# A change to a kernel

A Trainium2 kernel in Tile. Each change is traced through the code before it is run; then its result is given, and at the end why.

## The inputs

From the reference program:

~~~python
D_MODEL = 1024
BATCH = 1
SEQ = 1024
DEPTH = 2
HEAD_DIM = 64
N_HEADS = 4
GROUP_W = N_HEADS * HEAD_DIM
N_GROUPS = 4
D_MIX = N_GROUPS * GROUP_W
ROPE_THETA = 10000.0
ATT_BLOCK = 128
NEG = -1e30
LN_EPS = 1e-5
A_KV_HEADS = 2
A_WINDOW = 128
B_CONV = 4
B_CHUNK = 128
B_FBIAS_LO = 3.0
B_FBIAS_HI = 6.0
C_CHUNK = 64
C_EPS = 1e-6
CMP_LEN = 32
CMP_STRIDE = 16
SLC_LEN = 64
N_SEL = 8
NSA_WINDOW = 512
SLC_QBLOCK = 32
FORCE_SCORE = 1e6
DN_ALPHA = (2.0 * DEPTH) ** 0.25
DN_BETA = (8.0 * DEPTH) ** -0.25
SPLITS = (
    ('a_q', GROUP_W), ('a_k', A_KV_HEADS * HEAD_DIM), ('a_v', A_KV_HEADS * HEAD_DIM), ('a_z', GROUP_W),
    ('b_qk', 2 * GROUP_W), ('b_v', GROUP_W), ('b_if', 2 * N_HEADS), ('b_o', GROUP_W), ('b_z', GROUP_W),
    ('c_q', GROUP_W), ('c_f', GROUP_W), ('c_i', GROUP_W), ('c_z', GROUP_W),
    ('d_q', GROUP_W), ('d_kv', 6 * HEAD_DIM), ('d_g', 3 * N_HEADS), ('d_z', GROUP_W),
)
N_COLS = sum(size for _, size in SPLITS)
def setup_inputs(seed: int = 0) -> dict:
    key = jax.random.key(seed)
    ks = jax.random.split(key, 17)
    f32 = jnp.float32
    nrm = lambda k, shape, s: s * jax.random.normal(k, shape, f32)
    x = jax.random.normal(ks[0], (BATCH, SEQ, D_MODEL), f32)
    ln0_g = 1.0 + nrm(ks[1], (D_MODEL,), 0.02)
    ln0_b = nrm(ks[2], (D_MODEL,), 0.02)
    w_in = nrm(ks[3], (DEPTH, D_MODEL, N_COLS), D_MODEL ** -0.5)
    off_f = _col_offset('b_if') + N_HEADS
    b_in = nrm(ks[4], (DEPTH, N_COLS), 0.02)
    b_in = b_in.at[:, off_f:off_f + N_HEADS].add(jnp.linspace(B_FBIAS_LO, B_FBIAS_HI, N_HEADS, dtype=f32))
    a_sinks = nrm(ks[5], (DEPTH, N_HEADS), 0.5)
    b_conv_w = nrm(ks[6], (DEPTH, B_CONV, 2 * GROUP_W), B_CONV ** -0.5)
    b_conv_b = nrm(ks[7], (DEPTH, 2 * GROUP_W), 0.02)
    c_lb = nrm(ks[8], (DEPTH, GROUP_W), 0.5)
    c_norm_g = 1.0 + nrm(ks[9], (DEPTH, GROUP_W), 0.02)
    d_cmp_pe = nrm(ks[10], (DEPTH, 2, CMP_LEN, HEAD_DIM), 0.02)
    d_cmp_w1 = nrm(ks[11], (DEPTH, 2, CMP_LEN * HEAD_DIM, HEAD_DIM), (CMP_LEN * HEAD_DIM) ** -0.5)
    d_cmp_w2 = nrm(ks[12], (DEPTH, 2, HEAD_DIM, HEAD_DIM), HEAD_DIM ** -0.5)
    w_out = nrm(ks[13], (DEPTH, D_MIX, D_MODEL), DN_BETA * D_MIX ** -0.5)
    ln_g = 1.0 + nrm(ks[14], (DEPTH, D_MODEL), 0.02)
    ln_b = nrm(ks[15], (DEPTH, D_MODEL), 0.02)
    return {'x': x, 'ln0_g': ln0_g, 'ln0_b': ln0_b, 'w_in': w_in, 'b_in': b_in, 'a_sinks': a_sinks,
            'b_conv_w': b_conv_w, 'b_conv_b': b_conv_b, 'c_lb': c_lb, 'c_norm_g': c_norm_g,
            'd_cmp_pe': d_cmp_pe, 'd_cmp_w1': d_cmp_w1, 'd_cmp_w2': d_cmp_w2, 'w_out': w_out,
            'ln_g': ln_g, 'ln_b': ln_b}
def setup_inputs(seed=0):
    import zlib
    import numpy as np
    out = dict(_drawn_inputs(seed))
    spreads = {}
    factors = {'a_sinks': 8.0,
     'b_conv_b': 8.0,
     'c_lb': 6.222,
     'c_norm_g': 8.0,
     'd_cmp_pe': 8.0,
     'd_cmp_w1': 3.998}
    for name, (base, spread) in spreads.items():
        noise = np.random.default_rng([zlib.crc32(name.encode()), seed]).standard_normal(out[name].shape)
        drawn = base * np.exp(spread * noise) if base else spread * noise
        out[name] = jnp.asarray(drawn.astype(out[name].dtype))
    for name, factor in factors.items():
        out[name] = (out[name] * factor).astype(out[name].dtype)
    return out
~~~

## The kernel

This version passes the check below. Parts that the changes do not touch are left out, as marked.

~~~python
import math
from contextlib import ExitStack
import numpy as np
import concourse.bass as bass
import concourse.tile as tile
from concourse import mybir
from concourse._compat import with_exitstack
F32 = mybir.dt.float32
F32R = mybir.dt.float32r
BF16 = mybir.dt.bfloat16
I8 = mybir.dt.int8
AF = mybir.ActivationFunctionType
OP = mybir.AluOpType
AX = mybir.AxisListType
PSUM = bass.MemoryType.PSUM
T, D, DEPTH = 1024, 1024, 2
# ... lines 17 to 23 stand in the diff
LN_EPS = 1e-5
C_EPS = 1e-6
ALPHA = (2.0 * DEPTH) ** 0.25
# ... lines 27 to 76 left out
def consts():
# ... lines 78 to 97 left out
    cur = t // 64
    forced = (j == 0) | (j == cur) | (j == cur - 1)
    keep = np.where(forced | (j > cur), 0.0, 1.0)
    add = np.where(j > cur, NEG, np.where(forced, 1e6, 0.0))
# ... lines 102 to 110 left out
    sel = np.zeros((128, 4, 128), np.float32)
# ... lines 112 to 115 left out
def bc(ap, n, axis):
    dims = [list(x) for x in ap.ap]
    dims.insert(1 + axis, [0, n])
    return bass.AP(tensor=ap.tensor, offset=ap.offset, ap=dims)
# ... lines 120 to 122 left out
def tile_hybrid(ctx, tc, I, out, dbg=None, depth=DEPTH):
    nc = tc.nc
    V, S, G, PE, SY = nc.vector, nc.scalar, nc.gpsimd, nc.tensor, nc.sync
    def f(ap):
        return ap.bitcast(F32)
    const = ctx.enter_context(tc.tile_pool(name="const", bufs=1))
    fix = ctx.enter_context(tc.tile_pool(name="fix", bufs=1))
    wp = ctx.enter_context(tc.tile_pool(name="wp", bufs=2))
    sm = ctx.enter_context(tc.tile_pool(name="sm", bufs=1))
    mp = ctx.enter_context(tc.tile_pool(name="mp", bufs=1))
    pj = ctx.enter_context(tc.tile_pool(name="pj", bufs=2, space=PSUM))
    psS = ctx.enter_context(tc.tile_pool(name="psS", bufs=3, space=PSUM))
# ... lines 135 to 149 stand in the diff
        st = sm.tile([128, 2, 6], F32, tag="st", name="st", bufs=2)
        for j in range(2):
            V.bn_stats(out=st[:, j, :], in_=x_t[:, j * 512:(j + 1) * 512])
        mv = sm.tile([128, 2], F32, tag="mv", name="mv", bufs=2)
        V.bn_aggr(out=mv, in_=st)
        ve = sm.tile([128, 4], F32, tag="ve", name="ve", bufs=2)
        V.tensor_scalar(ve[:, 0:1], mv[:, 1:2], LN_EPS, None, op0=OP.add)
        S.activation(out=ve[:, 1:2], in_=ve[:, 0:1], func=AF.Ln)
        S.activation(out=ve[:, 2:3], in_=ve[:, 1:2], func=AF.Exp, scale=-0.5)
        V.tensor_tensor(ve[:, 1:2], ve[:, 2:3], ve[:, 2:3], op=OP.mult)
        V.tensor_tensor(ve[:, 1:2], ve[:, 1:2], ve[:, 0:1], op=OP.mult)
        V.tensor_scalar(ve[:, 1:2], ve[:, 1:2], -0.5, 1.5, op0=OP.mult, op1=OP.add)
        V.tensor_tensor(ve[:, 3:4], ve[:, 1:2], ve[:, 2:3], op=OP.mult)
        V.scalar_tensor_tensor(x_t, x_t, mv[:, 0:1], gb[0], op0=OP.subtract, op1=OP.mult)
        V.scalar_tensor_tensor(x_t, x_t, ve[:, 3:4], gb[1], op0=OP.mult, op1=OP.add)
    def load_gb(g, b, tag=None):
        if tag is not None:
            gb2 = mp.tile([128, 2, D], F32, tag=tag, name="gb2")
            gb = [gb2[:, 0, :], gb2[:, 1, :]]
        else:
            gb = [mp.tile([128, D], F32, tag="P", name="gb", bufs=PB) for _ in range(2)]
# ... lines 171 to 200 stand in the diff
            ps = pj.tile([128, 512], F32, tag="pj", name="ps_t")
            for i in range(4):
                PE.transpose(ps[:, i * 128:(i + 1) * 128], h_t[:, (4 * j + i) * 128:(4 * j + i + 1) * 128], ident)
# ... lines 204 to 207 left out
            V.tensor_tensor(lo, p3, f(hi), op=OP.subtract)
    def load_piece(src, n):
        w = wp.tile([128, 2, 2, 276], F32R, tag="W", name="w_split", bufs=WB)
        wr = wp.tile([128, 2, 276], F32, tag="wraw", name="w_raw", bufs=2)
        hi, lo, w3 = w[:, 0, :, :n], w[:, 1, :, :n], wr[:, :, :n]
        SY.dma_start(w3, src.rearrange("p (k n) -> p k n", k=2))
        S.copy(out=hi, in_=w3)
        G.tensor_tensor(lo, w3, f(hi), op=OP.subtract)
        return hi, lo
    def load_in(l, ch):
# ... lines 218 to 229 stand in the diff
                b = hT['lo'][:, k, t * 128:(t + 1) * 128]
                hi, lo = W[k // 2][0][:, k % 2, :], W[k // 2][1][:, k % 2, :]
                PE.matmul(ps[:, :n], a, hi, start=(k == 0), stop=False)
                PE.matmul(ps[:, :n], a, lo, start=False, stop=False)
                PE.matmul(ps[:, :n], b, hi, start=False, stop=(k == 7))
            evac(t, ps[:, :n], bias)
    def proj_feat(l, ch, evac):
        n = len(CHUNKS[ch])
        W = load_in(l, ch)
        for m in range(n // 128):
            ps = pj.tile([128, 512], F32, tag="pj", name="ps_f")
            for k in range(8):
                a = W[k // 2][0][:, k % 2, m * 128:(m + 1) * 128]
                b = W[k // 2][1][:, k % 2, m * 128:(m + 1) * 128]
# ... lines 244 to 248 left out
            evac(m, ps)
    def sigmoid_to(e, src, nb):
        S.activation(out=e, in_=src, func=AF.Exp, scale=-1.0, bias=nb)
# ... lines 252 to 258 stand in the diff
                        bc(ctab, 2 * H, 0), op=OP.mult)
# ... lines 260 to 267 stand in the diff
        for h in range(H):
            PE.transpose(ps[:, h, :P], src[:, h, :], ident[:P, :P])
        S.copy(out=dst[0:64], in_=ps[:, :H, :w])
        if extra is not None:
# ... lines 272 to 286 stand in the diff
        nk = i + 1 - k0
        n0 = nk if nk <= 4 else (nk + 1) // 2
        cuts = [(0, n0 * 128)] + ([(n0 * 128, nk * 128)] if n0 < nk else [])
        lo_mask = win and (i - k0) * 128 == win
        stt = sm.tile([128, 4, 2, 4], F32, tag="stt", name="stt", bufs=3)
        P = []
        for c, (a, b) in enumerate(cuts):
            n = b - a
            hb = 4 if n <= 128 else 2 if n <= 256 else 1
            Pc = [mp.tile([128, 2, 512], F32, tag="P", name="P", bufs=PB) for _ in range(2)]
            P.append(Pc)
            for h0 in range(0, NH, hb):
                Sp = psS.tile([128, 512], F32, tag="S", name="S_ps")[:, :hb * n].rearrange("p (h k) -> p h k", h=hb)
# ... lines 300 to 338 left out
        for c, (a, b) in enumerate(cuts):
            for h in SCALE_ORDER:
                p_ = P[c][h // 2][:, h % 2, :b - a]
# ... lines 342 to 346 left out
    def values(sc, Vt, O, first, last):
        k0, cuts, P = sc
        nk = cuts[-1][1] // 128
        for c, (a, b) in enumerate(cuts):
            for kb in range(a // 128, b // 128):
                ps = psT.tile([128, 4, 128], F32, tag="T", name="ps_pt")
                for h in range(NH):
                    PE.transpose(ps[:, h, :], P[c][h // 2][:, h % 2, kb * 128 - a:kb * 128 - a + 128], ident)
                PT = mp.tile([128, 4, 128], F32, tag="PT", name="PT", bufs=PTB)
# ... lines 356 to 363 left out
    lay, hd = {}, {}
    def groups(stage):
        l, hf = stage // 2, stage % 2
        T0 = NTH * hf
# ... lines 368 to 372 left out
        fb = lay['fb']
        gi = sm.tile([128, NTH, 20], F32, tag="gi", name="gi")
        def pb(ch, m):
            j = FB[ch] + m
            return fb[:, 0, j:j + 1], fb[:, 1, j:j + 1]
        def new_y():
            return mp.tile([128, 2, 2, TH], F32R, tag="Y", name="Y")
        def y_split(Y, t, yf):
            y3 = yf.rearrange("p (a b) -> p a b", a=2)
# ... lines 382 to 390 stand in the diff
                        hi, lo = W[2 * c2 + j]
                        o_ = ps[:, j * 256:(j + 1) * 256]
                        for k in range(2):
                            a = Y[:, 0, k, t * 128:(t + 1) * 128]
                            b = Y[:, 1, k, t * 128:(t + 1) * 128]
                            PE.matmul(o_, a, hi[:, k, :], start=(k == 0 and j == 0), stop=False)
                            PE.matmul(o_, a, lo[:, k, :], start=False, stop=False)
                            PE.matmul(o_, b, hi[:, k, :], start=False, stop=(k == 1 and j == 1))
                    a_ = acc[:, t, c2 * 512:(c2 + 1) * 512]
                    if first:
                        V.scalar_tensor_tensor(a_, a_, ALPHA, ps, op0=OP.mult, op1=OP.add)
                    else:
                        V.tensor_tensor(a_, a_, ps, op=OP.add)
            if dbg is not None and l == 0:
                yb = mp.tile([128, 2, TH], F32, tag="P", name="dbg_y", bufs=PB)
                V.tensor_tensor(yb, f(Y[:, 0]), f(Y[:, 1]), op=OP.add)
                SY.dma_start(dbg[hf, :, 2 * grp:2 * grp + 2, :], yb)
        def proj_silu(ch, Z, scale=None):
            def ev(m, ps):
# ... lines 410 to 412 left out
                if scale is not None:
                    V.tensor_scalar(z, z, scale(m), None, op0=OP.mult)
                V.scalar_tensor_tensor(z, ps, b, z, op0=OP.add, op1=OP.mult)
            proj_feat(l, ch, ev)
        def new_z(nm):
            return mp.tile([128, 2, TH], F32, tag="Z", name=nm)
        def ev_q(dst):
            def ev(t, ps, bias):
# ... lines 421 to 427 stand in the diff
                kt = sm.tile([128, 2, 64], F32, tag="qt", name="kt")
                V.tensor_tensor(kt.rearrange("p a b -> p (a b)"), ps[:, 0:128], bias[:, 0:128], op=OP.add)
                V.tensor_tensor(Vt[:, T1 + t].rearrange("p a b -> p (a b)"), ps[:, 128:256], bias[:, 128:256], op=OP.add)
                if rest is not None:
                    V.tensor_tensor(rest[:, t, :], ps[:, 256:276], bias[:, 256:276], op=OP.add)
                kr = sm.tile([128, 2, 64], F32, tag="kr", name="kr")
                rope(kr, kt, 2, cos[:, T0 + t, :], sin[:, T0 + t, :])
                c_ = slice((T1 + t) * 128, (T1 + t + 1) * 128)
                stack_k(kr, dst[:, 0:2, c_], 128, 128, extra=None if extra is None else extra[0:64, c_])
            return ev
        def group_D():
# ... lines 439 to 448 stand in the diff
                    h_t = mp.tile([128, D], F32, tag="P", name="h_t", bufs=PB)
                    SY.dma_start(h_t, I['x'][(T0 + t) * 128:(T0 + t + 1) * 128, :] if l == 0 else hd[hf][t])
                if l == 0:
                    norm(h_t, gb)
                    if hf == 1:
                        SY.dma_start(hd[1][t], h_t)
                to_feature(h_t, t)
            if hf == 0:
                lay['Vd'] = mp.tile([128, NT, 2, 64], F32, tag="Vd", name="Vd")
                lay['KD'] = mp.tile([128, 3, T], F32R, tag="KD", name="KD")
                G.dma_start(lay['KD'][64:80, 2, :], I['onehot'])
                lay['vc'] = sm.tile([64, 64], F32, tag="vc", name="vc")
                G.memset(lay['vc'], 0.0)
# ... lines 462 to 474 stand in the diff
            if hf == 1:
                for z, rows in enumerate(kv_rows):
                    G.tensor_copy(XT[rows, z, 0:16], xtail[rows])
            def ev_dx(m, ps):
                b, nb = pb('dx', 0)
                for z, rows in enumerate(kv_rows):
                    S.activation(out=XT[rows, z, 16:528], in_=ps[rows], func=AF.Identity, bias=b[rows])
                    if hf == 0:
                        G.tensor_copy(xtail[rows], XT[rows, z, 512:528])
# ... lines 484 to 487 left out
            w1 = [mp.tile([128, 16, 64], F32, tag="P", name="w1", bufs=PB) for _ in range(2)]
# ... lines 489 to 493 left out
            Hps = psO.tile([128, 256], F32, tag="O", name="Hps")
# ... lines 495 to 498 left out
            hb = sm.tile([128, 1], F32, tag="hb", name="hb")
# ... lines 500 to 502 left out
            hs = sm.tile([128, 32], F32, tag="hs", name="hs")
            sigmoid_to(hs, hx, 0.0)
            V.tensor_tensor(hx, hx, hs, op=OP.mult)
            c_ps = [psS.tile([32, 64], F32, tag="S", name="c_ps") for _ in range(2)]
            for z in range(2):
                PE.matmul(c_ps[z][0:nb_, :], hx[64 * z:64 * z + 64, 0:nb_], w2[64 * z:64 * z + 64, :], start=True, stop=True)
            V.tensor_copy(vc[32 * hf:32 * hf + nb_, :], c_ps[1][0:nb_, :])
            kc = sm.tile([32, 2, 64], F32, tag="Ad", name="kc")
            G.memset(kc, 0.0)
# ... lines 512 to 519 stand in the diff
            yield 'mix'
            if stage > 0:
                for t in range(NTH):
                    SY.dma_start(acc[:, t, :], hd[hf][t])
            def front(t):
                i = T0 + t
                A1, A2 = stack_q(qd[:, t, :])
                Sc = psS.tile([128, 512], F32, tag="S", name="Sc")
                Sc3 = Sc[:, :4 * nc_].rearrange("p (h n) -> p h n", h=4)
# ... lines 529 to 535 left out
                P3 = Pc[:, :, :nc_]
# ... lines 537 to 544 left out
                if hf == 1:
# ... lines 546 to 553 left out
                    V.tensor_tensor(im[:, 0, :], im[:, 0, :], impk[:, t, 0, :], op=OP.mult)
                    V.tensor_tensor(im[:, 0, :], im[:, 0, :], impk[:, t, 1, :], op=OP.add)
                    V.max(out=im[:, 1, 0:8], in_=im[:, 0, :])
# ... lines 557 to 563 stand in the diff
                return A1, A2, Pc, im, win
            def middle(t, fr):
                A1, A2, Pc, im, win = fr
                if hf == 1:
                    mt = psT.tile([128, 128], F32, tag="T", name="mt")
                    PE.transpose(mt[0:16, :], im[:, 3, :], ident)
                    V.tensor_copy(A2[64:80], bc(mt[0:16, :], 4, 0))
                slc = scores(T0 + t, 0, A1, A2, lambda h, a, b: KD[:, 0, a:b], KD[0:80, 2, :] if hf else None,
                             gs[:, t, :, 1], 0)
                pcT = psT.tile([64, 4, 128], F32, tag="T", name="pcT")
                for h in range(NH):
                    PE.transpose(pcT[0:nc_, h, :], Pc[:, h, :nc_], ident)
                PcT = mp.tile([128, 4, 128], F32, tag="PT", name="PcT", bufs=PTB)
                S.copy(out=PcT[0:nc_], in_=pcT[0:nc_])
                O = psO.tile([128, 256], F32, tag="O", name="O")
# ... lines 579 to 584 left out
            for t in range(NTH):
                slc, O = middle(t, fr)
# ... lines 587 to 592 left out
                yf = sm.tile([128, 256], F32, tag="yf", name="yf", bufs=2)
# ... lines 594 to 598 left out
        def group_C():
            Vc = mp.tile([128, NTH, 256], F32, tag="Vrec", name="Vc")
# ... lines 601 to 623 left out
            KQ = mp.tile([128, 2, NTH, 2, 128], F32, tag="KQ", name="KQ")
# ... lines 625 to 649 left out
                E = [mp.tile([128, 4, 256], F32, tag="P", name="E", bufs=PB) for _ in range(2)]
# ... lines 651 to 677 left out
                    SAB = [psS.tile([128, 4, 2, 64], F32, tag="S", name="S_ab") for _ in range(2)]
# ... lines 679 to 710 left out
            for c in range(NTH):
# ... lines 712 to 715 left out
                O = psO.tile([128, 256], F32, tag="O", name="Oc")
                for ct in range(2):
                    for hh in range(2):
                        h = 2 * ct + hh
                        rows = slice(64 * hh, 64 * hh + 64)
# ... lines 721 to 724 left out
                if i < NT - 1:
                    kt_ps = psT.tile([128, 256], F32, tag="T", name="kt_ps")
# ... lines 727 to 730 left out
                    s_ps = psT.tile([128, 2, 64], F32, tag="T", name="s_ps")
# ... lines 732 to 742 left out
                sq = sm.tile([128, 256], F32, tag="sq", name="sq")
                S.activation(out=sq, in_=O, func=AF.Square)
                ms = psT.tile([128, 256], F32, tag="T", name="ms")
                for hh in range(2):
                    rows = slice(64 * hh, 64 * hh + 64)
# ... lines 748 to 754 left out
                yf = sm.tile([128, 256], F32, tag="yf", name="yfc", bufs=2)
# ... lines 756 to 760 left out
        def group_A():
            if hf == 0:
                lay['Va'] = mp.tile([128, NTH + 1, 2, 64], F32, tag="Va", name="Va")
                lay['KA'] = mp.tile([128, 2, TH + 128], F32R, tag="KA", name="KA")
                lay['sk'] = sm.tile([128, 2, NH], F32, tag="sk", name="sk")
                SY.dma_start(lay['sk'][:, 0, :], row_bc(I['sinks'][l]))
                V.tensor_scalar(lay['sk'][:, 1, :], lay['sk'][:, 0, :], -1.0, None, op0=OP.mult)
            Va, KA, sk = lay['Va'], lay['KA'], lay['sk']
            if hf == 1:
                G.tensor_copy(Va[:, 0], Va[:, NTH])
# ... lines 771 to 777 stand in the diff
            yield 'mix'
            def front(t):
                i = T0 + t
                A1, A2 = stack_q(qa[:, t, :])
                k0 = max(0, i - 1)
                return scores(i, k0, A1, A2,
                              lambda h, a, b: KA[:, h // 2, 128 * (k0 - T0 + 1) + a:128 * (k0 - T0 + 1) + b], None,
                              None, 128, sink=sk)
            fr = front(0)
            for t in range(NTH):
# ... lines 788 to 790 left out
                O = psO.tile([128, 256], F32, tag="O", name="Oa")
                values(sc, lambda kb, g: Va[:, kb - T0 + 1, g, :], O, True, True)
# ... lines 793 to 795 left out
                yf = sm.tile([128, 256], F32, tag="yf", name="yfa", bufs=2)
                V.tensor_tensor(yf.rearrange("p (a b) -> p a b", a=2), O.rearrange("p (a b) -> p a b", a=2),
                                Za[:, :, t * 128:(t + 1) * 128], op=OP.mult)
                y_split(Y, t, yf)
# ... lines 800 to 807 stand in the diff
                lay['cw'] = sm.tile([128, 4, 5], F32, tag="cw", name="cw")
# ... lines 809 to 815 stand in the diff
                def ev(m, ps):
                    j = base + m
                    b, nb = pb('bq' if base == 0 else 'bk', m)
                    if m == 0:
                        lay['xc'] = mp.tile([128, 2, 3 + TH], F32, tag="ca", name="xc")
                    xc = lay['xc'][:, m, :]
                    G.tensor_copy(xc[:, 0:3], ctail[:, j, :])
                    S.activation(out=xc[:, 3:], in_=ps, func=AF.Identity, bias=b)
                    if hf == 0:
# ... lines 825 to 837 left out
            lf = mp.tile([128, 4, 128], F32, tag="PT", name="lf", bufs=PTB)
# ... lines 839 to 847 left out
            r_ps = psT.tile([128, 2, 128], F32, tag="T", name="r_ps")
            for z in range(2):
                PE.transpose(r_ps[:, z, :], lf[:, z, :], ident)
            R = mp.tile([128, 4, 128], F32, tag="A2", name="R", bufs=AB)
            rB, rU, rM, rE = (R[:, z, :] for z in range(4))
# ... lines 853 to 855 left out
            V.tensor_tensor_scan(rM, rU, rU, NEG, op0=OP.max, op1=OP.max)
            V.memset(rk, 0.0)
            if hf == 1:
                V.tensor_copy(rk[0:4, 0:1], mcar[0:4, :])
            for c in range(NTH):
                p_ = slice(32 * c, 32 * c + 4)
                dst = rk[32 * c + 32:32 * c + 36, 0:1] if c < NTH - 1 else mcar[0:4, :]
                V.tensor_scalar(dst, rM[p_, 127:128], rk[p_, 0:1], rB[p_, 127:128], op0=OP.max, op1=OP.add)
            V.tensor_scalar(rM, rM, rk[:, 0:1], None, op0=OP.max)
# ... lines 865 to 874 stand in the diff
                i = T0 + c
                cs_ = slice(c * 128, (c + 1) * 128)
                p_ = slice(32 * c, 32 * c + 4)
                SW = [psS.tile([128, 512], F32, tag="S", name="SW") for _ in range(2)]
                for hh in range(2):
                    PE.matmul(SW[hh][:, 0:256].rearrange("p (h t) -> p h t", h=2), identb, bc(masks[:, 2, :], 2, 0),
                              start=True, stop=False)
                    for ct in range(2):
                        h = 2 * ct + hh
                        PE.matmul(SW[hh][:, ct * 128:(ct + 1) * 128], sel[p_, h * 128:(h + 1) * 128], rM[p_, :],
                                  start=False, stop=(ct == 1))
                for ct in range(2):
                    for hh in range(2):
                        rows = slice(64 * hh, 64 * hh + 64)
                        PE.matmul(SW[hh][:, 256 + ct * 128:256 + (ct + 1) * 128], QK[rows, 2 + ct, cs_], QK[rows, ct, cs_],
                                  start=True, stop=True)
# ... lines 891 to 936 stand in the diff
                    sb = mp.tile([128, 2, TH], F32, tag="ca", name="sb")
                    def ev_bo(m, ps):
                        b, nb = pb('bo', m)
                        s = sb[:, m, :]
                        sigmoid_to(s, ps, nb)
# ... lines 942 to 948 stand in the diff
                        PE.transpose(kt_ps[:, p * 128:(p + 1) * 128], QK[:, 2 + p, cs_], ident)
# ... lines 950 to 975 stand in the diff
            if next(g_) == 'mix':
                return True
        return False
    todo = (g_ for stage in range(2 * depth) for g_ in groups(stage))
    cur = next(todo)
    projections(cur, 99)
    while cur is not None:
        ahead = next(todo, None)
        done = ahead is None
        for t in range(NTH):
            next(cur)
            if not done:
                done = projections(ahead, PER_TILE if t < NTH - 1 else 99)
        next(cur, None)
        cur = ahead
def prep(inputs):
    g = {k: np.asarray(v) for k, v in inputs.items()}
    L = g['w_in'].shape[0]
    a = {}
    a['x'] = np.ascontiguousarray(g['x'].reshape(T, D))
    a['ln0_g'], a['ln0_b'], a['ln_g'], a['ln_b'] = g['ln0_g'], g['ln0_b'], g['ln_g'], g['ln_b']
# ... lines 997 to 999 left out
    a['b_col'] = np.concatenate([g['b_in'][:, CHUNKS[ch]].reshape(L, -1, 128).transpose(0, 2, 1) for ch in FEAT], -1)
    wo = g['w_out'][:, Y_ROWS, :].reshape(L, 4, 2, 128, 4, 256)
# ... lines 1002 to 1016 left out
def build(arrays, depth=DEPTH, debug=False):
    import concourse.bacc as _bacc
    nc = _bacc.Bacc("TRN2", target_bir_lowering=False, num_devices=1)
    I = {k: nc.dram_tensor(f"in_{k}", v.shape, mybir.dt.from_np(v.dtype), kind="ExternalInput").ap()
# ... lines 1021 to 1024 left out
        tile_hybrid(tc, I, out, dbg=dbg, depth=depth)
# ... lines 1026 to 1032 left out
~~~

## The check

Each version is built for the chip and then run in the instruction-level simulator with its race detector on. The run must end, and the outputs must be finite and agree with the reference within bounds. A version can fail by a data race, a semaphore race, a deadlock, NaN or inf, wrong values, a read of memory that it has not written, or a refusal by the build. The simulator fills memory that was never written with NaN and refuses most reads of bytes that still belong to an earlier tile. Tile gives a tile its slot at its first write; tiles of one tag take their slots in the order in which the code first writes them, while other ready work may be reordered; a deadlock over slots is found when the kernel is built. The race detector takes semaphore waits and drains, with what follows from them, as order. Queue order serves between TensorE's matmuls and transposes, except in the row-tile case below; on another engine it does not order a compute instruction's write after an earlier compute instruction's read, whatever the distance. It also counts as data races, when nothing orders them, two engines on one PSUM bank and 32-partition quadrant, reads included; two matmuls from different row tiles of one tiling mode into one bank and quadrant; and two Pool instructions in which different Q7 cores both read or both write the same 16 partitions, the cores being counted from each operand's start partition. A wait on an engine's compute instruction covers its earlier compute instructions. Most reads of SBUF or PSUM bytes last written under another tensor's name are refused, padding included.

## Change 1, to the kernel above

~~~diff
--- before.py
+++ after.py
@@ -17,7 +17,7 @@
 NT = T // 128
 TH = T // 2
 NTH = NT // 2
-WB, AB, PB, PTB, PER_TILE = 5, 2, 7, 4, 1
+WB, AB, PB, PTB, PER_TILE = 6, 2, 6, 3, 1
 SCALE_ORDER, SCALE_ACT = (1, 0, 3, 2), (1, 3)
 HD, NH = 64, 4
 NEG = -1e30
@@ -135,15 +135,14 @@
     psT = ctx.enter_context(tc.tile_pool(name="psT", bufs=2, space=PSUM))
     dram = ctx.enter_context(tc.tile_pool(name="dram", bufs=2, space=bass.MemoryType.DRAM))
     psO = ctx.enter_context(tc.tile_pool(name="psO", bufs=1, space=PSUM))
-    def cload(name, shape, dt=F32):
-        t_ = const.tile(shape, dt, name=name + "_sb")
-        SY.dma_start(t_, I[name])
+    def cload(name, shape, q=SY):
+        t_ = const.tile(shape, F32, name=name + "_sb")
+        q.dma_start(t_, I[name])
         return t_
     def row_bc(src):
         return bass.AP(tensor=src.tensor, offset=src.offset, ap=[[0, 128], [1, src.shape[-1]]])
     acc = fix.tile([128, NTH, D], F32, tag="acc", name="acc")
-    for t in range(NTH):
-        SY.dma_start(acc[:, t, :], I['x'][t * 128:(t + 1) * 128, :])
+    SY.dma_start(acc[:, 0, :], I['x'][0:128, :])
     ident = cload('ident', [128, 128])
     S.preload_act_table_set("natural_log_exp_and_others")
     def norm(x_t, gb):
@@ -171,30 +170,33 @@
         SY.dma_start(gb[0], row_bc(g))
         SY.dma_start(gb[1], row_bc(b))
         return gb
+    gb0 = load_gb(I['ln0_g'], I['ln0_b'])
+    for t in range(1, NTH):
+        S.dma_start(acc[:, t, :], I['x'][t * 128:(t + 1) * 128, :])
+    cos = cload('cos', [128, NT, 32], S)
+    sin = cload('sin', [128, NT, 32], S)
     masks = const.tile([128, 3, 128], BF16, name="masks_bf")
     cmask = const.tile([128, NT, 64], BF16, name="cmask_bf")
     identb = const.tile([128, 128], BF16, name="ident_bf")
-    m_ = mp.tile([128, 512], F32, tag="P", name="m_", bufs=PB)
-    SY.dma_start(m_[:, :384], I['masks'].rearrange("p a b -> p (a b)"))
-    V.tensor_copy(masks.rearrange("p a b -> p (a b)"), m_[:, :384])
-    m_ = mp.tile([128, 512], F32, tag="P", name="m_", bufs=PB)
-    SY.dma_start(m_, I['cmask'].rearrange("p a b -> p (a b)"))
-    V.tensor_copy(cmask.rearrange("p a b -> p (a b)"), m_)
-    V.tensor_copy(identb, ident)
-    rowok = cload('rowok', [128, 1])
-    cos = cload('cos', [128, NT, 32])
-    sin = cload('sin', [128, NT, 32])
-    rope_e = cload('rope_e', [32, 2, 64])
-    impk = cload('impk', [128, NTH, 2, 16])
+    rowok = const.tile([128, 1], F32, name="rowok_sb")
+    rope_e = const.tile([32, 2, 64], F32, name="rope_e_sb")
+    impk = const.tile([128, NTH, 2, 16], F32, name="impk_sb")
     lvm = const.tile([128, 7, 64], I8, name="lvm_i8")
-    m_ = mp.tile([128, 512], F32, tag="P", name="m_", bufs=PB)
-    SY.dma_start(m_[:, :448], I['lvm'])
-    V.tensor_copy(lvm.rearrange("p a b -> p (a b)"), m_[:, :448])
-    sel = cload('sel', [128, 512])
+    sel = const.tile([128, 512], F32, name="sel_sb")
     ones = const.tile([128, 128], F32, name="ones")
-    V.memset(ones, 1.0)
+    G.memset(ones, 1.0)
     c_eps = const.tile([128, 1], F32, name="c_eps")
-    V.memset(c_eps, C_EPS)
+    G.memset(c_eps, C_EPS)
+    G.tensor_copy(identb, ident)
+    def load_consts():
+        for name, dst in (('masks', masks), ('cmask', cmask), ('lvm', lvm)):
+            d2 = dst.rearrange("p a b -> p (a b)")
+            n = d2.shape[1]
+            m_ = mp.tile([128, 512], F32, tag="P", name="m_", bufs=PB)
+            SY.dma_start(m_[:, :n], I[name] if name == 'lvm' else I[name].rearrange("p a b -> p (a b)"))
+            G.tensor_copy(d2, m_[:, :n])
+        for name, dst in (('rowok', rowok), ('rope_e', rope_e), ('impk', impk), ('sel', sel)):
+            SY.dma_start(dst, I[name])
     hT = {}
     def to_feature(h_t, t):
         for j in range(2):
@@ -218,12 +220,14 @@
         n = len(CHUNKS[ch])
         o = 8 * CH_OFF[ch]
         return [load_piece(I['w_in'][l, :, o + 2 * q_ * n:o + 2 * (q_ + 1) * n], n) for q_ in range(4)]
-    def proj_tok(l, ch, evac):
+    def proj_tok(l, ch, evac, before=None):
         n = len(CHUNKS[ch])
         W = load_in(l, ch)
         bias = wp.tile([128, 276], F32, tag="bias", name="bias")
         SY.dma_start(bias[:, :n], row_bc(I['b_row'][l, CH_OFF[ch]:CH_OFF[ch] + n]))
         for t in range(NTH):
+            if before is not None:
+                before(t)
             ps = pj.tile([128, 512], F32, tag="pj", name="ps_p")
             for k in range(8):
                 a = hT['hi'][:, k, t * 128:(t + 1) * 128]
@@ -252,7 +256,7 @@
         V.tensor_scalar(e, e, BIG, None, op0=OP.min)
         S.activation(out=e, in_=e, func=AF.Ln, bias=1.0)
         S.activation(out=e, in_=e, func=AF.Exp, scale=-1.0)
-    def rope(dst, src, H, ctab, stab, P=128):
+    def rope(dst, src, H, ctab, stab, P=128, twice=False):
         t1 = sm.tile([128, 4, 64], F32, tag="rp1", name="rp1")[:P, :H]
         t2 = sm.tile([128, 4, 64], F32, tag="rp2", name="rp2")[:P, :H]
         G.tensor_tensor(t1.rearrange("p h (z d) -> p (h z) d", z=2), src.rearrange("p h (z d) -> p (h z) d", z=2),
@@ -260,8 +264,10 @@
         sb = bc(stab, H, 0)
         G.tensor_tensor(t2[:, :, 0:32], src[:, :, 32:64], sb, op=OP.mult)
         G.tensor_tensor(t2[:, :, 32:64], src[:, :, 0:32], sb, op=OP.mult)
-        G.tensor_tensor(dst[:, :, 0:32], t1[:, :, 0:32], t2[:, :, 0:32], op=OP.subtract)
-        G.tensor_tensor(dst[:, :, 32:64], t1[:, :, 32:64], t2[:, :, 32:64], op=OP.add)
+        if twice:
+            t1, t2 = bc(t1, 2, 1), bc(t2, 2, 1)
+        G.tensor_tensor(dst[..., 0:32], t1[..., 0:32], t2[..., 0:32], op=OP.subtract)
+        G.tensor_tensor(dst[..., 32:64], t1[..., 32:64], t2[..., 32:64], op=OP.add)
     def stack_k(src, dst, P, w, extra=None):
         H = src.shape[1]
         ps = psT.tile([64, 4, 128], F32, tag="T", name="ps_k")
@@ -272,15 +278,14 @@
             S.copy(out=extra, in_=ps[:, 0, :w])
         V.tensor_tensor(dst[64:128], ps[:, :H, :w], f(dst[0:64]), op=OP.subtract)
     def stack_q(q_t):
-        ps = psT.tile([64, 512], F32, tag="T", name="ps_q")
+        ps = psT.tile([128, 512], F32, tag="T", name="ps_q")
         for h in range(NH):
-            PE.transpose(ps[:, h * 128:(h + 1) * 128], q_t[:, 64 * h:64 * h + 64], ident)
+            PE.transpose(ps[:, h * 128:(h + 1) * 128], q_t[:, 128 * h:128 * h + 128], ident)
         A1 = mp.tile([128, 4, 128], F32R, tag="A1", name="A1", bufs=AB)
         A2 = mp.tile([80, 4, 128], F32R, tag="A2", name="A2", bufs=AB)
         a1 = A1.rearrange("p a b -> p (a b)")
-        S.activation(out=a1[0:64], in_=ps, func=AF.Copy, scale=HD ** -0.5)
-        V.tensor_scalar(a1[64:128], ps, HD ** -0.5, None, op0=OP.mult)
-        V.scalar_tensor_tensor(A2[0:64].rearrange("p a b -> p (a b)"), ps, HD ** -0.5, f(a1[0:64]),
+        S.activation(out=a1, in_=ps, func=AF.Copy, scale=HD ** -0.5)
+        V.scalar_tensor_tensor(A2[0:64].rearrange("p a b -> p (a b)"), ps[0:64], HD ** -0.5, f(a1[0:64]),
                                op0=OP.mult, op1=OP.subtract)
         return A1, A2
     def scores(i, k0, A1, A2, kcols, Kblk, weigh, win, sink=None):
@@ -382,9 +387,11 @@
             hi = Y[:, 0, :, t * 128:(t + 1) * 128]
             S.copy(out=hi, in_=y3)
             G.tensor_tensor(Y[:, 1, :, t * 128:(t + 1) * 128], y3, f(hi), op=OP.subtract)
-        def out_proj(grp, Y, first):
-            W = [load_piece(I['w_out'][l, grp, j], 256) for j in range(4)]
-            for t in range(NTH):
+        def load_out(grp):
+            return [load_piece(I['w_out'][l, grp, j], 256) for j in range(4)]
+        def out_proj(grp, Y, first, W=None, tiles=range(NTH)):
+            W = W or load_out(grp)
+            for t in tiles:
                 for c2 in range(2):
                     ps = pj.tile([128, 512], F32, tag="pj", name="ps_o")
                     for j in range(2):
@@ -421,7 +428,8 @@
                 qt = sm.tile([128, 4, 64], F32, tag="qt", name="qt")
                 V.tensor_tensor(qt, ps.rearrange("p (h d) -> p h d", h=4), bias[:, :256].rearrange("p (h d) -> p h d", h=4),
                                 op=OP.add)
-                rope(dst[:, t, :].rearrange("p (h d) -> p h d", h=4), qt, 4, cos[:, T0 + t, :], sin[:, T0 + t, :])
+                rope(dst[:, t, :].rearrange("p (h z d) -> p h z d", h=4, z=2), qt, 4, cos[:, T0 + t, :], sin[:, T0 + t, :],
+                     twice=True)
             return ev
         def ev_kv(dst, Vt, extra=None, rest=None, T1=T0):
             def ev(t, ps, bias):
@@ -439,10 +447,10 @@
             hT['hi'] = fix.tile([128, 8, TH], F32R, tag="hThi", name="hT_hi")
             hT['lo'] = fix.tile([128, 8, TH], F32R, tag="hTlo", name="hT_lo")
             if l == 0:
-                gb = load_gb(I['ln0_g'], I['ln0_b'])
+                gb = gb0 if hf == 0 else load_gb(I['ln0_g'], I['ln0_b'])
                 if hf == 1:
                     hd[1] = dram.tile([NTH, 128, D], F32, tag="hs1", name="hd1")
-            for t in range(NTH):
+            def bring(t):
                 if stage == 0:
                     h_t = acc[:, t, :]
                 else:
@@ -462,13 +470,11 @@
                 lay['Kc'] = sm.tile([128, 1, 64], F32R, tag="Kc", name="Kc")
                 lay['xtail'] = sm.tile([128, 16], F32, tag="xtail", name="xtail")
             Vd, KD, vc, Kc, xtail = (lay[k] for k in ('Vd', 'KD', 'vc', 'Kc', 'xtail'))
-            proj_tok(l, 'dkv', ev_kv(KD, Vd, KD[:, 2, :], gi))
+            qd = mp.tile([128, NTH, 512], F32, tag="q", name="qd")
+            proj_tok(l, 'dq', ev_q(qd), bring)
+            if stage == 0:
+                load_consts()
             yield
-            gs = sm.tile([128, NTH, NH, 3], F32, tag="gs", name="gs")
-            gsv = gs.rearrange("p t a b -> p t (a b)")
-            S.activation(out=gsv, in_=gi[:, :, 0:12], func=AF.Exp, scale=-1.0)
-            V.tensor_scalar(gsv, gsv, 1.0, None, op0=OP.add)
-            V.reciprocal(gsv, gsv)
             XT = mp.tile([128, 2, 544], F32, tag="ca", name="XT")
             SY.dma_start(XT[:, :, 528:544], I['pe'][l])
             kv_rows = (slice(0, 64), slice(64, 128))
@@ -512,8 +518,12 @@
             V.tensor_copy(kc[0:nb_, 0, :], c_ps[0][0:nb_, :])
             rope(kc[:, 1:2, :], kc[:, 0:1, :], 1, rope_e[:, hf, 0:32], rope_e[:, hf, 32:64], P=32)
             stack_k(kc[:, 1:2, :], Kc[:, :, 32 * hf:32 * hf + 32], 32, 32)
-            qd = mp.tile([128, NTH, 256], F32, tag="q", name="qd")
-            proj_tok(l, 'dq', ev_q(qd))
+            proj_tok(l, 'dkv', ev_kv(KD, Vd, KD[:, 2, :], gi))
+            gs = sm.tile([128, NTH, NH, 3], F32, tag="gs", name="gs")
+            gsv = gs.rearrange("p t a b -> p t (a b)")
+            S.activation(out=gsv, in_=gi[:, :, 0:12], func=AF.Exp, scale=-1.0)
+            V.tensor_scalar(gsv, gsv, 1.0, None, op0=OP.add)
+            V.reciprocal(gsv, gsv)
             yield
             Y = new_y()
             nc_ = 32 * (hf + 1)
@@ -557,7 +567,7 @@
                     V.match_replace(out=im[:, 2, :], in_to_replace=im[:, 1, 0:8], in_values=im[:, 0, :], imm_value=-3e38)
                     V.tensor_tensor(im[:, 3, :], im[:, 0, :], im[:, 2, :], op=OP.is_equal)
                     V.tensor_scalar(im[:, 3, :], im[:, 3, :], NEG, None, op0=OP.mult)
-                V.tensor_tensor(P3, P3, gs[:, t, :, 0:1].to_broadcast([128, 4, nc_]), op=OP.mult)
+                G.tensor_tensor(P3, P3, gs[:, t, :, 0:1].to_broadcast([128, 4, nc_]), op=OP.mult)
                 k0 = max(0, i - 4)
                 win = scores(i, k0, A1, A2, lambda h, a, b: KD[:, 1, 128 * k0 + a:128 * k0 + b], None,
                              gs[:, t, :, 2], 512)
@@ -771,7 +781,7 @@
                 G.tensor_copy(KA[:, :, 0:128], f(KA[:, :, TH:]))
             proj_tok(l, 'akv', ev_kv(KA, Va, T1=1))
             yield
-            qa = mp.tile([128, NTH, 256], F32, tag="q", name="qa")
+            qa = mp.tile([128, NTH, 512], F32, tag="q", name="qa")
             proj_tok(l, 'aq', ev_q(qa))
             yield
             Y = new_y()
@@ -800,8 +810,12 @@
                 yield
             out_proj(0, Y, False)
         def group_B():
-            Vb = mp.tile([128, NTH, 256], F32, tag="Vrec", name="Vb")
-            proj_tok(l, 'bv', lambda t, ps, bias: V.tensor_tensor(Vb[:, t, :], ps, bias[:, :256], op=OP.add))
+            Vb = mp.tile([128, NTH, NH, 65], F32, tag="Vrec", name="Vb")
+            G.memset(Vb[:, :, :, 64:65], 1.0)
+            def ev_bv(t, ps, bias):
+                V.tensor_tensor(Vb[:, t, :, 0:64], ps.rearrange("p (h d) -> p h d", h=4),
+                                bias[:, :256].rearrange("p (h d) -> p h d", h=4), op=OP.add)
+            proj_tok(l, 'bv', ev_bv)
             yield
             QK = mp.tile([128, 4, TH], F32, tag="KQ", name="QK")
             if hf == 0:
@@ -809,7 +823,8 @@
                 SY.dma_start(lay['cw'], I['convw'][l])
                 lay['ct'] = sm.tile([128, 4, 3], F32, tag="ctail", name="ctail")
                 G.memset(lay['ct'], 0.0)
-                lay['Cs'] = sm.tile([128, 2, 2, 64], F32, tag="Cs", name="Cs")
+                lay['Cs'] = sm.tile([128, 2, 2, 65], F32, tag="Cs", name="Cs")
+                G.memset(lay['Cs'], 0.0)
                 lay['m'] = sm.tile([128, 1], F32, tag="mcar", name="mcar")
             cw, ctail, Cs, mcar = lay['cw'], lay['ct'], lay['Cs'], lay['m']
             def ev_conv(base):
@@ -865,10 +880,12 @@
             V.scalar_tensor_tensor(rB, rB, -1.0, rM, op0=OP.mult, op1=OP.subtract)
             V.tensor_scalar(rM, rM, -1.0, None, op0=OP.mult)
             V.tensor_scalar(rE, rM, rk[:, 0:1], None, op0=OP.add)
-            u_ps = psT.tile([128, 128], F32, tag="T", name="u_ps")
-            PE.transpose(u_ps, rU, ident)
-            uc = sm.tile([128, 128], F32, tag="uc", name="uc")
-            V.tensor_copy(uc, u_ps)
+            u_ps = psT.tile([128, 2, 128], F32, tag="T", name="u_ps")
+            PE.transpose(u_ps[:, 0, :], rU, ident)
+            PE.transpose(u_ps[:, 1, :], rB, ident)
+            uc = sm.tile([128, 2, 128], F32, tag="uc", name="uc")
+            V.tensor_copy(uc[:, 0, :], u_ps[:, 0, :])
+            S.activation(out=uc[:, 1, :], in_=u_ps[:, 1, :], func=AF.Exp)
             Y = new_y()
             yield 'mix'
             def front(c):
@@ -891,46 +908,53 @@
                 W = mp.tile([128, 4, 128], F32, tag="A1", name="Wb", bufs=AB)
                 for h in range(NH):
                     S.activation(out=W[:, h, :], in_=SW[h % 2][:, (h // 2) * 128:(h // 2 + 1) * 128], func=AF.Exp,
-                                 bias=uc[:, 32 * c + h:32 * c + h + 1])
+                                 bias=uc[:, 0, 32 * c + h:32 * c + h + 1])
                 wl = sm.tile([128, 2, 4], F32, tag="wl", name="wl", bufs=3)
                 G.tensor_copy(wl[:, 0, :], W[:, :, 127])
                 PTb = mp.tile([128, 4, 128], F32, tag="PT", name="PTb", bufs=PTB)
                 for hh in range(2):
                     V.tensor_tensor(PTb[:, hh:4:2, :], W[:, hh:4:2, :], SW[hh][:, 256:512].rearrange("p (c t) -> p c t", c=2),
                                     op=OP.mult)
-                xb = psT.tile([128, 2, 2, 128], F32, tag="T", name="xb")
-                for z, row in ((0, rE), (1, rB)):
-                    for p in range(2):
-                        PE.matmul(xb[:, z, p, :], sel[p_, 256 * p + 64:256 * p + 192], row[p_, :], start=True, stop=True)
-                WE = mp.tile([128, 2, 2, 128], F32, tag="PT", name="WE", bufs=PTB)
+                qw = None
+                xb = psT.tile([128, 2, 128], F32, tag="T", name="xb")
+                for p in range(2):
+                    PE.matmul(xb[:, p, :], sel[p_, 256 * p + 64:256 * p + 192], rE[p_, :], start=True, stop=True)
+                WE = sm.tile([128, 2, 128], F32, tag="sq", name="WE")
                 S.activation(out=WE, in_=xb, func=AF.Exp)
-                G.tensor_copy(wl[:, 1, 0:2], WE[:, 0, :, 127])
-                qw = None
+                G.tensor_copy(wl[:, 1, 0:2], WE[:, :, 127])
                 if i > 0:
                     qw = sm.tile([128, 2, 128], F32, tag="qe", name="qw", bufs=2)
-                    G.tensor_tensor(qw, QK[:, 0:2, cs_], WE[:, 0], op=OP.mult)
-                return PTb, WE, qw, wl
+                    G.tensor_tensor(qw, QK[:, 0:2, cs_], WE, op=OP.mult)
+                return PTb, qw, wl
+            if l < depth - 1:
+                hd[hf] = dram.tile([NTH, 128, D], F32, tag=f"hs{hf}", name=f"hs{hf}")
+            def finish(t, gb):
+                norm(acc[:, t, :], gb)
+                dst = out[(T0 + t) * 128:(T0 + t + 1) * 128, :] if l == depth - 1 else hd[hf][t]
+                SY.dma_start(dst, acc[:, t, :])
             nx = front(0)
             for c in range(NTH):
                 i = T0 + c
                 cs_ = slice(c * 128, (c + 1) * 128)
-                PTb, WE, qw, wl = nx
+                PTb, qw, wl = nx
                 if c < NTH - 1:
                     nx = front(c + 1)
-                ND = psO.tile([128, 2, 2, 128], F32, tag="O", name="ND")
-                for z in range(2):
-                    for h in range(NH):
-                        rows = slice(64 * (h % 2), 64 * (h % 2) + 64)
-                        PE.matmul(ND[rows, z, h // 2, :], Vb[:, c, 64 * h:64 * h + 64] if z == 0 else ones[:, 0:64],
-                                  PTb[:, h, :], start=(z == 0 and h < 2), stop=(i == 0 and z == 1 and h >= 2))
-                        if i > 0:
-                            PE.matmul(ND[rows, z, h // 2, :], Cs[rows, h // 2, z, :], qw[rows, h // 2, :],
-                                      start=False, stop=(z == 1 and h >= 2))
-                dn = sm.tile([128, 2, 128], F32, tag="sq", name="dn")
-                S.activation(out=dn, in_=ND[:, 1], func=AF.Abs)
-                V.tensor_tensor(dn, dn, WE[:, 1], op=OP.max)
-                V.reciprocal(dn, dn)
-                V.tensor_tensor(dn, dn, ND[:, 0], op=OP.mult)
+                ND = psO.tile([128, NH, 65], F32, tag="O", name="ND")
+                if i > 0:
+                    for p in range(2):
+                        PE.matmul(ND[:, 2 * p:2 * p + 2, :], qw[:, p, :], Cs[:, p], start=(p == 0), stop=False)
+                for h in range(NH):
+                    PE.matmul(ND[:, h, :], PTb[:, h, :], Vb[:, c, h, :], start=(i == 0 and h == 0), stop=(h == NH - 1))
+                dn = sm.tile([128, 2, NH], F32, tag="dn", name="dn", bufs=2)
+                V.tensor_copy(dn[:, 0, :], ND[:, :, 64])
+                V.scalar_tensor_tensor(dn[:, 0, :], dn[:, 0, :], -1.0, dn[:, 0, :], op0=OP.mult, op1=OP.max)
+                V.tensor_tensor(dn[:, 0, :], dn[:, 0, :], uc[:, 1, 32 * c:32 * c + 4], op=OP.max)
+                V.reciprocal(dn[:, 1, :], dn[:, 0, :])
+                hb = sm.tile([128, NH, 64], F32, tag="hb4", name="hb4")
+                V.tensor_tensor(hb, ND[:, :, 0:64], dn[:, 1, :].unsqueeze(2).to_broadcast([128, NH, 64]), op=OP.mult)
+                h_ps = psT.tile([128, 2, 128], F32, tag="T", name="h_ps")
+                for p in range(2):
+                    PE.transpose(h_ps[:, p, :], hb[:, 2 * p:2 * p + 2, :].rearrange("p a b -> p (a b)"), ident)
                 if c == 0:
                     Zb = new_z("Zb")
                     proj_silu('bz', Zb)
@@ -942,7 +966,7 @@
                         G.tensor_tensor(Zb[:, m, :], Zb[:, m, :], s, op=OP.mult)
                     proj_feat(l, 'bo', ev_bo)
                 yf = sm.tile([128, 256], F32, tag="yf", name="yfb", bufs=2)
-                G.tensor_tensor(yf.rearrange("p (a b) -> p a b", a=2), dn, Zb[:, :, cs_], op=OP.mult)
+                V.tensor_tensor(yf.rearrange("p (a b) -> p a b", a=2), h_ps, Zb[:, :, cs_], op=OP.mult)
                 if i < NT - 1:
                     kt_ps = psT.tile([128, 256], F32, tag="T", name="ktb_ps")
                     for p in range(2):
@@ -950,26 +974,31 @@
                     kw = sm.tile([128, 4, 64], F32, tag="kh", name="kw")
                     V.tensor_tensor(kw, kt_ps.rearrange("p (h d) -> p h d", h=4),
                                     wl[:, 0, :].unsqueeze(2).to_broadcast([128, 4, 64]), op=OP.mult)
-                    s_ps = psT.tile([128, 2, 2, 64], F32, tag="T", name="sb_ps")
+                    s_ps = psT.tile([128, 2, 65], F32, tag="T", name="sb_ps")
                     for h in range(NH):
-                        for z in range(2):
-                            PE.matmul(s_ps[64 * (h % 2):64 * (h % 2) + 64, h // 2, z, :], kw[:, h, :],
-                                      Vb[:, c, 64 * h:64 * h + 64] if z == 0 else ones[:, 0:64], start=True, stop=True)
-                    for p in range(2):
+                        PE.matmul(s_ps[64 * (h % 2):64 * (h % 2) + 64, h // 2, :], kw[:, h, :], Vb[:, c, h, :],
+                                  start=True, stop=True)
+                    for hh in range(2):
+                        rows = slice(64 * hh, 64 * hh + 64)
                         if i == 0:
-                            V.tensor_copy(Cs[:, p], s_ps[:, p])
+                            V.tensor_copy(Cs[rows, :, hh, :], s_ps[rows])
                         else:
-                            V.scalar_tensor_tensor(Cs[:, p], Cs[:, p], wl[:, 1, p:p + 1], s_ps[:, p], op0=OP.mult, op1=OP.add)
+                            for p in range(2):
+                                V.scalar_tensor_tensor(Cs[rows, p, hh, :], Cs[rows, p, hh, :], wl[rows, 1, p:p + 1], s_ps[rows, p, :],
+                                                       op0=OP.mult, op1=OP.add)
                 y_split(Y, c, yf)
+                if stage == 2 * depth - 1:
+                    if c == 0:
+                        Wo = load_out(1)
+                        gb = load_gb(I['ln_g'][l], I['ln_b'][l])
+                    out_proj(1, Y, False, Wo, [c])
+                    finish(c, gb)
                 yield
-            out_proj(1, Y, False)
-            gb = load_gb(I['ln_g'][l], I['ln_b'][l], 'KQ')
-            if l < depth - 1:
-                hd[hf] = dram.tile([NTH, 128, D], F32, tag=f"hs{hf}", name=f"hs{hf}")
-            for t in range(NTH):
-                norm(acc[:, t, :], gb)
-                dst = out[(T0 + t) * 128:(T0 + t + 1) * 128, :] if l == depth - 1 else hd[hf][t]
-                SY.dma_start(dst, acc[:, t, :])
+            if stage < 2 * depth - 1:
+                out_proj(1, Y, False)
+                gb = load_gb(I['ln_g'][l], I['ln_b'][l], 'KQ')
+                for t in range(NTH):
+                    finish(t, gb)
         return [group_D(), group_C(), group_A(), group_B()]
     def projections(g_, n):
         for _ in range(n):
~~~

### Trace

**Step 1. Hunks.**
- Constants: tag W 5→6, tag P 7→6, tag PT 4→3.
- Prologue: `cload` takes a queue; `gb0` (two P tiles) is loaded early; `acc` tiles 1-3, `cos`, `sin` load from ACT; `ones`, `c_eps`, `identb` move to Pool; `load_consts` defers masks, cmask, lvm, rowok, rope_e, impk, sel.
- `proj_tok`: hook `before(t)`.
- `rope`: `twice` writes each head two times.
- `stack_q`: 128-row transposes into a 128×512 psT tile.
- `out_proj`: takes `W`, `tiles`.
- `ev_q`: 512-wide `dst`.
- `group_D`: `bring(t)`; 'dq' first, 'dkv' and `gs` last; the `P3` multiply on Pool.
- `group_A`: `qa` 512 wide.
- `group_B`: `Vb` with a ones column, `Cs` 65 wide and zeroed, `uc` two planes, `WE` on tag "sq", `ND` token-major, new `dn`, `hb4`, `h_ps`, `s_ps`, new `Cs` update; the last stage projects and normalises per chunk.

**Step 2. SBUF, bytes per partition.** W: +2·2·276·4 = 4416. P: a slot is 2·512·4 = 4096, −4096. PT: −2048. Tag q: 4096→8192, +4096. Vrec: 4160 against 4096, +64. `uc` +512, `hb4` +1024, `dn` two small slots, `Cs` 1040 against 1024. Net about +4 KiB. Several tile sizes stand in left-out lines, so the total cannot be formed; this remains open as a risk.

**Step 3. Slots of tag P (6).** Stage 0: `gb0` holds two until `bring(3)`; then three `m_` tiles pass through, each freed by its copy. Does `scores` fit? For `slc` at i = 7, nk = 8, n0 = 4, two cuts, four P tiles. `front` for i = 4..7 has k0 = i−4, nk = 5, two cuts, four tiles, held until `values(win)`. Together that would be eight in code order, more than the passing seven, so some slots of `win` are likely freed first, by reordered work or in lines 579–592, which are left out. The live count at PB = 6 is therefore not shown.
Stage 1 and 2 `bring`: `gb` (2, layer 0) and four `h_t` are written after `next(cur)` returns for chunk 0 of `group_B`, whose printed mix takes no P tile. Each `h_t` is freed by `to_feature`. That fits.
Last stage: `gb` holds two P tiles; nothing else competes, since `ahead` is None.

**Step 4. Reading `hd` in `bring`.** Stage 2 reads `hd[0]`, written by `finish` at the end of stage 0, long before in code order. Stage 1's `group_B` reassigns `hd[1]` after 'mix' (tag "hs1", bufs 2); its earlier contents were read into `acc` in stage 1's `group_D`. Stage 3's `bring` runs during stage 2's `group_B` and reads the `hd[1]` finished in stage 1. Stage 2's `group_B` does not reassign `hd[0]`, as `l < depth - 1` is false. Each read follows its write.

**Step 5. Slots of W (6) and PT (3).** A projection holds four W pieces. In the last stage, c = 0 issues 'bz', 'bo', then `load_out(1)`, whose four stay to c = 3 with no later W user. For PT, `group_B` now holds `PTb` of c and c+1; `lf` is dead after `r_ps`. In `values` each `PT` is freed by its matmuls, beside at most `PcT`. Three suffice.

**Step 6. Tag "sq", one slot.** `WE` of front(c+1) is written after `WE` of front(c) has been read by the `wl` copy and `qw`, both inside `front`. `dn` has left that tag, so no cycle forms. Tag q: `qd` is now written during the previous `group_B`, when `qa` is dead.

**Step 7. Deferred constants.** 'dq' uses `cos`, `sin`, `ident` only, all loaded before. `rope_e` is read after the first `yield`, hence after `load_consts()`. `masks`, `sel`, `impk` belong to mixes. The Pool copies cast fp32 to bf16 and int8 from SBUF to SBUF over the same 128 partitions; the masks in `lvm` were cast by VectorE before. No PSUM operand reaches Pool: `P3` is a view of `Pc`, whose allocation is left out, but `Pc` feeds `PE.transpose` as input and so lies in SBUF. `gs` is written before the `yield` that precedes 'mix'.

**Step 8. `rope` twice and `stack_q`.** `bc(t1, 2, 1)` inserts [0, 2] at index 2: shape [p, h, 2, 64], matching "p h z d". Head h fills columns 128h..128h+127 with two copies; the transpose puts q on rows 0–63 and again on 64–127, as `a1` held before. The second half is now written by ScalarE too. `A2` reads `ps[0:64]` and `a1[0:64]`, so it waits on the activation; the bank is not shared in time.

**Step 9. `ND` accumulation.** 4·65·4 = 1040 bytes, one bank. The Trainium skill, page "PSUM — Partial Sum Buffer", states that a first matmul clears the written-bits of the whole bank on the 32-partition quadrants that it writes, and that later matmuls overwrite where the bit is clear and add where it is set. For i = 0: h = 0 starts, h = 1..3 overwrite columns 65h onward. For i = 5: p = 0 starts on columns 0–129, p = 1 overwrites 130–259, the four head matmuls add. All contract over 128 partitions, so no row tiles are mixed. `qw[:, p, :]` is [128 features, 128 tokens]; `Cs[:, p]` is [128, 2, 65], block-diagonal: rows of half hh are nonzero only in plane hh, and the rest stay at `G.memset(lay['Cs'], 0.0)`. Output slot 2p+hh is head h. `PTb[:, h, :]` was the moving operand with keys on partitions; as stationary it gives tokens on partitions. Column 64 is the former `ones` product.

**Step 10. Denominator.** `rB` rows 32c+h transpose to columns 32c+h of `uc[:, 1]`, taken after the rewrite of `rB`, as the old `xb` used it; Exp of all rows equals the old values on used rows. Could unused rows overflow? `rB` there depends on `lf`, filled in left-out lines; only columns 32c..32c+3 are read on. `u_ps` is read by VectorE and ScalarE in one bank; Tile serialises same-bank pairs of two engines within a tensor. |x| as max(−x, x) is right.

**Step 11. `h_ps`, `s_ps`, `Cs`.** Tag T has two slots. `h_ps` stays live across 'bz' and 'bo', which use `pj`; `yf` frees it before `kt_ps` and `s_ps`. Its layout is feature (hh, d) by p, as old `dn`. Each `s_ps` matmul is start-and-stop; clearing bits leaves data. The update reads `Cs[rows]`, `wl[rows]` from one start partition and one PSUM input, which is legal. `Cs` for hf = 1 carries over; i = 0 overwrites the diagonal blocks.

**Step 12. Last stage.** `out_proj(1, Y, False, Wo, [c])` reads `Y` columns of chunk c just written by `y_split`; `finish(c, gb)` follows the add into `acc[:, c]`. Stage 0's `acc` is normalised in place by `bring` before any `out_proj`.

**Step 13. Weighing.** No printed line yields a certain fault. Open risks are the P count at six slots (deadlock at build), the 4 KiB of growth, and overflow in unused `uc` columns. The riskiest new access is the full-width read of `Cs[:, p]`, closed by `G.memset(lay['Cs'], 0.0)`. The forecast is a pass.

Verdict before the run: it passes the check (chance of passing: 62 in 100).

### Result

The version passed the check.

## Why change 1 passed

A near version produced NaN or inf:

~~~text
output 0 (1, 1024, 1024): relative error nan (under 2e-2 is asked for); farthest at (0, 512, 0): nan for 1.8401362895965576; 524288 of 1048576 elements are not finite
~~~

From that version to this one (the hunks that bear on the fault; 9 others are left out):

~~~diff
--- before.py
+++ after.py
@@ -923,4 +927,10 @@
                     G.tensor_tensor(qw, QK[:, 0:2, cs_], WE, op=OP.mult)
                 return PTb, qw, wl
+            if l < depth - 1:
+                hd[hf] = dram.tile([NTH, 128, D], F32, tag=f"hs{hf}", name=f"hs{hf}")
+            def finish(t, gb):
+                norm(acc[:, t, :], gb)
+                dst = out[(T0 + t) * 128:(T0 + t + 1) * 128, :] if l == depth - 1 else hd[hf][t]
+                SY.dma_start(dst, acc[:, t, :])
             nx = front(0)
             for c in range(NTH):
@@ -978,14 +988,16 @@
                                                        op0=OP.mult, op1=OP.add)
                 y_split(Y, c, yf)
+                if stage == 2 * depth - 1:
+                    if c == 0:
+                        Wo = load_out(1)
+                        gb = load_gb(I['ln_g'][l], I['ln_b'][l])
+                    out_proj(1, Y, False, Wo, [c])
+                    finish(c, gb)
                 yield
-            out_proj(1, Y, False)
-            gb = load_gb(I['ln_g'][l], I['ln_b'][l], 'KQ')
-            if l < depth - 1:
-                hd[hf] = dram.tile([NTH, 128, D], F32, tag=f"hs{hf}", name=f"hs{hf}")
-            for t in range(NTH):
-                yield
-                norm(acc[:, t, :], gb)
-                dst = out[(T0 + t) * 128:(T0 + t + 1) * 128, :] if l == depth - 1 else hd[hf][t]
-                SY.dma_start(dst, acc[:, t, :])
+            if stage < 2 * depth - 1:
+                out_proj(1, Y, False)
+                gb = load_gb(I['ln_g'][l], I['ln_b'][l], 'KQ')
+                for t in range(NTH):
+                    finish(t, gb)
         return [group_D(), group_C(), group_A(), group_B()]
     def projections(g_, n):
@@ -997,5 +1009,4 @@
     cur = next(todo)
     projections(cur, 99)
-    late = None
     while cur is not None:
         ahead = next(todo, None)
@@ -1003,12 +1014,8 @@
         for t in range(NTH):
             next(cur)
-            if late is not None:
-                next(late, None)
             if not done:
                 done = projections(ahead, PER_TILE if t < NTH - 1 else 99)
-        if late is not None:
-            next(late, None)
         next(cur, None)
-        late, cur = cur, ahead
+        cur = ahead
 def prep(inputs):
     g = {k: np.asarray(v) for k, v in inputs.items()}
~~~

The fragile place is the tail of `group_B`. The rule comes from the driver's code. After 'mix' a group gets `NTH` calls of `next(cur)` and one `next(cur, None)`, and code beyond a further `yield` is never issued.

In this version the last stage calls `finish(c, gb)` before each chunk's `yield`, so chunks 0 to 3 are all stored. Earlier stages run `for t in range(NTH): finish(t, gb)` with no `yield`, inside the closing `next(cur, None)`. That puts them ahead of the next `group_D`'s `SY.dma_start(acc[:, t, :], hd[hf][t])`. The kernel before the change was protected the same way, since its tail loop had no `yield`.

The near version put a `yield` before each `norm` and left the rest to `late`. After the last group, `late, cur = cur, ahead` sets `cur` to None and `while cur is not None` ends. Stage 3's four stores, rows 512 to 1023, were never issued, and unwritten memory holds NaN in the simulator. That is 512·1024 = 524288 elements, starting at (0, 512, 0), as the message reports.

Whether its finite rows were right is not shown: the message does not say, and that version's reload of `acc` in `group_D` is not among the printed hunks. The pass is a simulator result; the chip was not run.

The trace in hindsight. The forecast was right. Step 12 came nearest the deciding point, placing `out_proj` and `finish(c, gb)` within each chunk of the last stage, and step 4 ordered the `hd` reads after `finish`. No step counted the `yield`s against the driver's `next` calls or set `finish` against the reload of `acc` in `group_D`.

The result settles the open doubts for this build and these inputs: the growth of step 2 (recounted 4048 bytes before padding) fits, six P slots give no deadlock (step 3), and the Exp over unused columns in step 10 did not fail the check. Steps 3, 5, 7 and 10 rested partly on left-out lines.

To carry over. When work is moved across a `yield` in generators interleaved by a driver loop, count the `next` calls each generator receives, the last one included. Check that every output store is issued, and that it comes before the next group reloads the same buffer.
